# A change to a kernel

A Trainium2 kernel in raw Bass. Each change is traced through the code before it is run; then its result is given, and at the end why.

## The inputs

From the reference program:

~~~python
D_MODEL = 1024
BATCH = 1
SEQ = 512
DEPTH = 1
MIX_WIDTH = D_MODEL
SGU_WIDTH = MIX_WIDTH // 2
SGU_HEADS = 4
SGU_HEAD_DIM = SGU_WIDTH // SGU_HEADS
SGU_CHUNK = 128
RET_WIDTH = MIX_WIDTH - SGU_WIDTH
RET_HEADS = 4
RET_HEAD_DIM = RET_WIDTH // RET_HEADS
RET_CHUNK = 128
ROPE_BASE = 10000.0
IN_WIDTH = 2 * SGU_WIDTH + 4 * RET_WIDTH
IN_SPLITS = (SGU_WIDTH, 2 * SGU_WIDTH, 2 * SGU_WIDTH + RET_WIDTH,
             2 * SGU_WIDTH + 2 * RET_WIDTH, 2 * SGU_WIDTH + 3 * RET_WIDTH)
PEER_HEADS = 8
PEER_N_KEYS = 128
PEER_N_EXPERTS = PEER_N_KEYS * PEER_N_KEYS
PEER_TOPK = 16
PEER_QUERY_DIM = 256
PEER_KEY_DIM = PEER_QUERY_DIM // 2
PEER_TOKEN_BLOCK = 128
LN_EPS = 1e-5
GN_EPS = 1e-5
DEEPNORM_ALPHA = (2.0 * DEPTH) ** 0.25
DEEPNORM_BETA = (8.0 * DEPTH) ** -0.25
kernel_name = "hybrid_sgu_retention_peer_deepnorm"
_drawn_inputs = setup_inputs
def setup_inputs(seed: int = 0) -> dict:
    key = jax.random.key(seed)
    ks = jax.random.split(key, 20)
    f32 = jnp.float32
    nrm = lambda k, shape, scale: jax.random.normal(k, shape, f32) * scale
    base_decay = jnp.asarray(np.log(2.0 ** (5.0 + np.arange(RET_HEADS)) - 1.0), f32)
    return {
        "x": jax.random.normal(ks[0], (BATCH, SEQ, D_MODEL), f32),
        "w_in": nrm(ks[1], (DEPTH, D_MODEL, IN_WIDTH), D_MODEL ** -0.5),
        "sgu_ln_w": 1.0 + nrm(ks[2], (DEPTH, SGU_WIDTH), 0.02),
        "sgu_ln_b": nrm(ks[3], (DEPTH, SGU_WIDTH), 0.02),
        "sgu_w_s": nrm(ks[4], (DEPTH, SGU_HEADS, SGU_CHUNK, SGU_CHUNK), SGU_CHUNK ** -0.5),
        "sgu_b": 1.0 + nrm(ks[5], (DEPTH, SGU_HEADS, SGU_CHUNK), 0.02),
        "ret_decay_fwd": base_decay[None] + nrm(ks[6], (DEPTH, RET_HEADS), 0.05),
        "ret_decay_bwd": base_decay[None] + nrm(ks[7], (DEPTH, RET_HEADS), 0.05),
        "ret_gn_w": 1.0 + nrm(ks[8], (DEPTH, RET_WIDTH), 0.02),
        "w_out": nrm(ks[9], (DEPTH, MIX_WIDTH, D_MODEL), DEEPNORM_BETA * MIX_WIDTH ** -0.5),
        "ln1_w": 1.0 + nrm(ks[10], (DEPTH, D_MODEL), 0.02),
        "ln1_b": nrm(ks[11], (DEPTH, D_MODEL), 0.02),
        "peer_w_q": nrm(ks[12], (DEPTH, D_MODEL, PEER_HEADS * PEER_QUERY_DIM), D_MODEL ** -0.5),
        "peer_sub_keys": nrm(ks[13], (DEPTH, PEER_HEADS, 2, PEER_N_KEYS, PEER_KEY_DIM), PEER_KEY_DIM ** -0.5),
        "peer_u": nrm(ks[14], (DEPTH, PEER_N_EXPERTS, D_MODEL), D_MODEL ** -0.5),
        "peer_v": nrm(ks[15], (DEPTH, PEER_N_EXPERTS, D_MODEL), DEEPNORM_BETA),
        "ln2_w": 1.0 + nrm(ks[16], (DEPTH, D_MODEL), 0.02),
        "ln2_b": nrm(ks[17], (DEPTH, D_MODEL), 0.02),
    }
def setup_inputs(seed=0):
    import zlib
    import numpy as np
    out = dict(_drawn_inputs(seed))
    spreads = {}
    factors = {'sgu_ln_w': 3.209,
     'sgu_ln_b': 3.275,
     'sgu_b': 3.139,
     'ret_gn_w': 3.358,
     'ln2_w': 2.855,
     'ln2_b': 2.874}
    for name, (base, spread) in spreads.items():
        noise = np.random.default_rng([zlib.crc32(name.encode()), seed]).standard_normal(out[name].shape)
        drawn = base * np.exp(spread * noise) if base else spread * noise
        out[name] = __import__('jax').numpy.asarray(drawn.astype(out[name].dtype))
    for name, factor in factors.items():
        out[name] = (out[name] * factor).astype(out[name].dtype)
    return out
~~~

## The kernel

This version passes the check below. Parts that the changes do not touch are left out, as marked.

~~~python
import numpy as np
import concourse.bass as bass
from concourse import mybir
from contextlib import ExitStack
P = 128
SEQ, D = 512, 1024
NT = SEQ // P
KC = D // P
GW = 512
HEADS = 4
PH, TOPK, NK = 8, 16, 128
RING = 8
TILE0 = 4
GATHERED = 2
GUNITS = GATHERED * PH
DENSE = (NT - GATHERED) * P
HALF = NK // 2
DRING = 4
FILL = list(range(16, HALF)) + list(range(16))
HEAD_ORDER = list(range(TILE0, PH)) + list(range(TILE0))
ALPHA = 2.0 ** 0.25
EPS = 1e-5
SCALE = float(P) ** -0.5
STRIP = 2 * SEQ - P
NEG = -3.0e38
GV, GU, GQ, GK, GRV, GG = range(6)
GROUP_COL = {GV: 512, GU: 0, GQ: 1024, GK: 1536, GRV: 2048, GG: 2560}
WRING = 4
WPART = 4
def static_jobs():
    jobs = []
    def add(kind, *arg, by):
        jobs.append((kind, arg, by))
    def split(g, *parts):
        for c in parts:
            jobs.append(("split", (g, c), None))
    def transposed(t):
        add("xT", t, 0, by="dve")
        add("xT", t, 1, by="dve")
# ... lines 40 to 71 left out
    def score(h):
        for m in range(NT):
            add("score", h, m, by="dve")
# ... lines 75 to 110 left out
    after = {(0, 4): (0,), (0, 14): (1,), (0, 26): (2,), (1, 6): (8,), (1, 14): (9,), (1, 22): (10,), (1, 30): (11,)}
    for r in range(2):
        for n in range(HALF // 2):
            add("act", r, n, by="act")
            for u in after.get((r, n), ()):
                jobs.append(("gelu", (u,), None))
        if r == 0:
            jobs.append(("gates", (), None))
            add("selT", 0, by="act")
            add("selT", 1, by="act")
        for n in range(DENSE // 8):
            add("gate", r, n, by="dve")
        for u in range(3, 8) if r == 0 else range(12, GUNITS):
# ... lines 124 to 128 left out
    for i, (kind, arg, by) in enumerate(jobs):
        if kind in ("split", "norm", "scale", "gelu", "gates", "expert"):
# ... lines 131 to 153 left out
def layer(nc, x, w_in, sgu_ln_w, sgu_ln_b, sgu_w_s, sgu_b, decay_fwd, decay_bwd, gn_w, w_out, ln1_w, ln1_b,
          w_q, sub_keys, peer_u, peer_v, ln2_w, ln2_b, rope, u_blocks, out):
    f32, i32 = mybir.dt.float32, mybir.dt.int32
    u32 = mybir.dt.uint32
    f32r = mybir.dt.float32r
    ALU, ACT = mybir.AluOpType, mybir.ActivationFunctionType
    AX = mybir.AxisListType
    JOBS, USED, FRONT = static_jobs()
    BANK = {(kind,) + arg: (b, n) for kind, arg, _, b, n in JOBS}
    ctx = ExitStack()
    with ctx:
        def sb(name, shape, dt=f32):
            return ctx.enter_context(nc.sbuf_tensor(name, shape, dt))
        def sem(name):
            return ctx.enter_context(nc.semaphore(name))
        def parts(name, shape):
            with nc.sbuf_tensor(name, shape, f32r) as view:
                return view
# ... lines 172 to 175 left out
        urow = [rows[:, s, :] for s in range(RING)]
        vrow = [rows[:, RING + s, :] for s in range(RING)]
        xlo = parts("x_lo", [P, NT * D])[:, :].rearrange("p (t k n) -> p t k n", t=NT, k=KC)
        xh = sb("xh", [P, NT * D])
        xhi = parts("x_hi", [P, KC * SEQ])[:, :].rearrange("p (k n) -> p k n", k=KC)
        xT = sb("xT", [P, KC, SEQ])
        def w_lo(g):
            return wparts[:, 2 * (g % 2), :, :]
        def w_hi(g):
            return wparts[:, 2 * (g % 2) + 1, :, :]
        def w_full(g):
            return wring[:, 2 * (g % 2), :, :]
# ... lines 188 to 192 left out
        S = pool_mem[:, 0:8192]
# ... lines 194 to 197 left out
        X = pool_mem[:, 4096:20480].rearrange("p (i n) -> p i n", i=HALF)
        lnp2 = S[:, 0:2048].rearrange("p (a n) -> p a n", a=2)
        S4 = S.rearrange("p (t q n) -> p t q n", t=NT, q=2 * PH)
        rv = S[:, 0:2048].rearrange("p (t n) -> p t n", t=NT)
        gate = S[:, 2048:4096].rearrange("p (t n) -> p t n", t=NT)
# ... lines 203 to 211 left out
        acc_rows = [y[:, t * D:(t + 1) * D] for t in range(GATHERED)]
# ... lines 213 to 222 left out
        ohj = y[:, 3072:4096].rearrange("p (b t n) -> p b t n", b=2, t=4)
        ohi = sb("ohi", [P, 2, 4, HALF])
        work = sb("work", [P, 768])
        ident = sb("ident", [P, P])
        iota = sb("iota", [P, NK])
# ... lines 228 to 231 left out
        top = sb("top", [P, 2, TOPK])
        topi = sb("topi", [P, 2, TOPK], u32)
        topf = sb("topf", [P, 2, TOPK])
        pos = sb("pos", [P, TOPK], u32)
        posab = sb("posab", [P, 2, TOPK], u32)
        posf = sb("posf", [P, 2, TOPK])
        pick = sb("pick", [P, 2, TOPK])
        best = sb("best", [P, GUNITS, TOPK])
        idx = sb("idx", [P, GUNITS, TOPK], i32)
        negmax = sb("negmax", [P, GUNITS])
        esum = sb("esum", [P, GUNITS])
        rsum = sb("rsum", [P, GUNITS])
        dots = sb("dots", [P, GUNITS, TOPK])
        wgt = sb("wgt", [P, GUNITS, TOPK])
        sel = sb("sel", [P, 2, 2, PH, TOPK])
        bestd = sb("bestd", [P, 2 * PH, TOPK])
        gated = sb("gated", [P, 2 * PH, TOPK])
        dsum = sb("dsum", [P, 2 * PH])
        selT = sb("selT", [P, 3, DENSE])
        ps = ctx.enter_context(nc.psum_tensor("ps", [P, 8, 512], f32))
        acc = [ps[:, 2 * k:2 * k + 2, :].rearrange("p a n -> p (a n)") for k in range(2)]
        full = [sem(f"bank_full{b}") for b in range(8)]
        free = [sem(f"bank_free{b}") for b in range(8)]
# ... lines 255 to 280 left out
        s_idx = sem("indices_ready")
        s_u = [sem(f"urow_gathered{s}") for s in range(RING)]
        s_v = [sem(f"vrow_gathered{s}") for s in range(RING)]
        s_dot, s_gel, s_vadd = sem("dots_done"), sem("gelu_ready"), sem("vrows_added")
# ... lines 285 to 287 left out
        s_gates, s_selT = sem("gates_ready"), sem("selT_ready")
        s_oh, s_ohd = sem("onehot_ready"), sem("onehot_used")
        s_act, s_wgtd = sem("dense_gelu_ready"), sem("dense_weights_ready")
# ... lines 291 to 297 left out
        def w_low(engine, g, c):
            ks = slice(c * KC // WPART, (c + 1) * KC // WPART)
            return engine.tensor_tensor(w_lo(g)[:, ks, :], w_full(g)[:, ks, :], w_hi(g)[:, ks, :].bitcast(f32),
                                        ALU.subtract)
# ... lines 302 to 304 left out
            def load_group(g, parts=range(WPART)):
                if g >= 2:
                    sp.wait_ge(s_wdone, g - 1)
                c0, n = GROUP_COL[g], KC // WPART
                for c in parts:
                    sp.dma_start(w_full(g)[:, c * n:(c + 1) * n, :], w_in3[:, c * n:(c + 1) * n, c0:c0 + GW]
                                 ).then_inc(s_w[g % 2][c], 16)
            def load_x(t):
                sp.dma_start(xh[:, t * D:(t + 1) * D], x[0, t * P:(t + 1) * P, :]).then_inc(s_x[t], 16)
# ... lines 314 to 372 left out
        def _(pool):
            nc.gpsimd.memset(ident[:], 0.0).then_inc(s_const, 1)
            nc.gpsimd.iota(iota[:], pattern=[[1, NK]], base=0, channel_multiplier=0,
                           allow_small_or_imprecise_dtypes=True).then_inc(s_const, 1)
            pool.wait_ge(s_const, 2)
            nc.gpsimd.affine_select(out=ident[:], in_=ident[:], compare_op=ALU.not_equal, fill=1.0, base=0,
                                    pattern=[[-1, P]], channel_multiplier=1).then_inc(s_const, 1)
            for g in range(GU, GG + 1):
                for c in range(WPART):
                    pool.wait_ge(s_whi, WPART * g + c + 1)
                    w_low(nc.gpsimd, g, c).then_inc(s_wlo, 1)
                if g == GK:
                    pool.wait_ge(s_mix, HEADS)
                    nc.gpsimd.iota(ahead, pattern=[[1, STRIP]], base=-(SEQ - P), channel_multiplier=-1,
                                   allow_small_or_imprecise_dtypes=True).then_inc(s_const, 1)
            pool.wait_ge(s_gain, 64)
            for t in range(NT):
                pool.wait_ge(s_gate, t + 1)
                nc.gpsimd.tensor_tensor(gate[:, t, :], gate[:, t, :], gains[:, 2, :], ALU.mult).then_inc(s_gg, 1)
            pool.wait_ge(s_gg, NT)
            for h in range(HEADS):
                pool.wait_ge(s_norm, h + 1)
                o = rnorm[:, h, :].rearrange("p (c n) -> p c n", c=NT)
                nc.gpsimd.tensor_tensor(o, o, gate[:, :, h * P:(h + 1) * P], ALU.mult).then_inc(s_rn, 1)
            pool.wait_ge(s_rT, HEADS)
            def gather_u(n):
                u, e = divmod(n, TOPK)
                if e == 0:
                    pool.wait_ge(s_idx, u + 1)
                if n >= RING:
                    pool.wait_ge(s_dot, n - RING + 1)
                nc.gpsimd.indirect_dma_start(urow[n % RING], None, peer_u2,
                                             bass.IndirectOffsetOnAxis(ap=idx[:, u, e:e + 1], axis=0)
                                             ).then_inc(s_u[n % RING], 16)
            def gather_v(n):
                u, e = divmod(n, TOPK)
                if n == 0:
                    pool.wait_ge(s_wdone, 8)
                if n >= RING:
                    pool.wait_ge(s_vadd, n - RING + 1)
                nc.gpsimd.indirect_dma_start(vrow[n % RING], None, peer_v2,
                                             bass.IndirectOffsetOnAxis(ap=idx[:, u, e:e + 1], axis=0)
                                             ).then_inc(s_v[n % RING], 16)
            lag = 2 * TOPK
            for n in range(GUNITS * TOPK + lag):
                if n < GUNITS * TOPK:
                    gather_u(n)
                if n >= lag:
                    gather_v(n - lag)
        @block.scalar
        def _(act):
            A = nc.scalar
            def copy(dst, src):
                return A.activation(dst, src, ACT.Copy)
            def exps(u):
                act.wait_ge(s_best, u + 1)
                A.activation(best[:, u, :], best[:, u, :], ACT.Exp, bias=negmax[:, u:u + 1],
                             accum_out=esum[:, u:u + 1]).then_inc(s_exp, 1)
            act.wait_ge(s_const, 3)
            A.activation(dots[:, 0, 0:1], ident[:, 0:1], ACT.Gelu)
            for kind, arg, by, b, n in JOBS:
# ... lines 434 to 438 left out
                if kind == "gelu":
                    u = arg[0]
                    exps(u)
                    act.wait_ge(s_dot, TOPK * (u + 1))
                    A.activation(dots[:, u, :], dots[:, u, :], ACT.Gelu).then_inc(s_gel, 1)
                    continue
                if kind == "gates":
                    act.wait_ge(s_off, 1)
                    A.activation(gated[:], gated[:], ACT.Exp).then_inc(s_dexp, 1)
                    continue
                if kind == "split":
                    g, c = arg
                    ks = slice(c * KC // WPART, (c + 1) * KC // WPART)
                    act.wait_ge(s_w[g % 2][c], 16 * (g // 2 + 1))
                    copy(w_hi(g)[:, ks, :], w_full(g)[:, ks, :]).then_inc(s_whi, 1)
                    continue
                if by != "act" and kind != "xT":
                    continue
                act.wait_ge(full[b], n + 1)
                bank = ps[:, b, :]
                bank4 = bank.rearrange("p (c n) -> p c n", c=4)
                if kind == "xT":
                    t, half = arg
                    copy(xhi[:, 4 * half:4 * half + 4, t * P:(t + 1) * P], bank4).then_inc(s_xhi, 1)
                elif kind == "gv":
                    A.activation(vln[:, arg[0], :], bank, ACT.Gelu).then_inc(free[b], 1)
                    A.drain().then_inc(s_gv, 1)
                elif kind == "wsT":
                    copy(wsT[:], bank4).then_inc(free[b], 1)
# ... lines 468 to 514 left out
                elif kind == "act":
                    r, n_ = arg
                    i = FILL[2 * n_] if r == 0 else 2 * n_
                    if i == 0 and r == 0:
                        act.wait_ge(s_chosen, 2 * PH)
                    if i == 48 and r == 0:
                        act.wait_ge(s_h, 2 * NT)
                    A.activation(X[:, i:i + 2, :], bank.rearrange("p (i n) -> p i n", i=2), ACT.Gelu
                                 ).then_inc(free[b], 1)
                    if n_ == HALF // 2 - 1:
                        A.drain().then_inc(s_act, 1)
                elif kind == "selT":
                    a = arg[0]
                    copy(selT[:, :, a * P:(a + 1) * P], bank4[:, 0:3, :]).then_inc(free[b], 1)
                    A.drain().then_inc(s_selT, 1)
            for t in range(GATHERED):
                for half in range(2):
                    act.wait_ge(s_ln2, 2 * t + half + 1)
                    c = half * 512
                    act.dma_start(out3[:, t, c:c + 512], acc_rows[t][:, c:c + 512]).then_inc(s_out, 16)
        @block.vector
        def _(dve):
            V = nc.vector
            fence = V.drain
            def rstd(var, n, post=None):
                v, r, a = nw[:, 0, 0:n], nw[:, 3, 0:n], nw[:, 1, 0:n]
                if n == 1:
# ... lines 542 to 563 left out
            def layer_norm(z, w, b, done=None, known=0):
                width = z.shape[-1]
                n = width // 512
                for i in range(known, n):
                    V.bn_stats(st[:, i, :], z[:, i * 512:(i + 1) * 512])
                fence()
                V.bn_aggr(mv[:, 0, :], st[:, 0:n, :].rearrange("p a b -> p (a b)"))
                r = rstd(mv[:, 0, 1:2], 1)
                for i in range(n):
                    c = slice(i * 512, (i + 1) * 512)
                    V.scalar_tensor_tensor(z[:, c], z[:, c], mv[:, 0, 0:1], w[:, c], ALU.subtract, ALU.mult)
                    fence()
                    last = V.scalar_tensor_tensor(z[:, c], z[:, c], r, b[:, c], ALU.mult, ALU.add)
                    if done is not None and i < n - 1:
                        last.then_inc(done, 1)
                return last
# ... lines 580 to 701 left out
            def residual(t, half):
                b, n = BANK["out", t, half]
                if half == 0:
                    dve.wait_ge(s_x[t], 32)
                dve.wait_ge(full[b], n + 1)
                z = xh[:, t * D + half * 512:t * D + half * 512 + 512]
                V.scalar_tensor_tensor(z, z, ALPHA, ps[:, b, :], ALU.mult, ALU.add).then_inc(free[b], 1)
            def first_norm(t, known=0):
                fence()
                layer_norm(xh[:, t * D:(t + 1) * D], lnp[:, 0, :], lnp[:, 1, :], s_h, known).then_inc(s_h, 1)
            def top16(src, values, index, spare):
                V.max(values[:, 0:8], src)
                fence()
                V.max_index(index[:, 0:8], values[:, 0:8], src)
                V.match_replace(spare, values[:, 0:8], src, NEG)
                fence()
                V.max(values[:, 8:16], spare)
                fence()
                V.max_index(index[:, 8:16], values[:, 8:16], spare)
            def choose(scores, values, chosen):
                eq = work[:, 0:512]
                cand = work[:, 0:256]
                spare = work[:, 512:768]
                for p in range(2):
                    top16(scores[:, p, :], top[:, p, :], topi[:, p, :], spare[:, p * NK:(p + 1) * NK])
                fence()
                V.tensor_copy(topf[:], topi[:])
                a = top[:, 0, :].unsqueeze(2).broadcast_to([P, TOPK, TOPK])
                bb = top[:, 1, :].unsqueeze(1).broadcast_to([P, TOPK, TOPK])
                V.tensor_tensor(cand.rearrange("p (a b) -> p a b", a=TOPK), a, bb, ALU.add)
                fence()
                top16(cand, values, pos[:], spare)
                fence()
                V.tensor_scalar(posab[:, 0, :], pos[:], 4, None, ALU.logical_shift_right)
                V.tensor_scalar(posab[:, 1, :], pos[:], 15, None, ALU.bitwise_and)
                fence()
                V.tensor_copy(posf[:], posab[:])
                fence()
                for p in range(2):
                    e3 = eq[:, p * 256:(p + 1) * 256].rearrange("p (k a) -> p k a", a=TOPK)
                    V.tensor_tensor(e3, posf[:, p, :].unsqueeze(2).broadcast_to([P, TOPK, TOPK]),
                                    iota[:, 0:TOPK].unsqueeze(1).broadcast_to([P, TOPK, TOPK]), ALU.is_equal)
                fence()
                for p in range(2):
                    e3 = eq[:, p * 256:(p + 1) * 256].rearrange("p (k a) -> p k a", a=TOPK)
                    V.tensor_tensor(e3, e3, topf[:, p, :].unsqueeze(1).broadcast_to([P, TOPK, TOPK]), ALU.mult)
                fence()
                V.tensor_reduce(chosen, eq.rearrange("p (q k a) -> p q k a", q=2, a=TOPK), AX.X, ALU.add)
                fence()
            def choose_gathered(u):
                t, h = divmod(u, PH)
                if t == 0 and h < TILE0:
                    dve.wait_ge(s_sc0, h + 1)
                elif t == 0:
                    dve.wait_ge(s_sc, 2 * (h - TILE0) + 2)
                else:
                    dve.wait_ge(s_sc, 2 * PH)
                choose(S4[:, t, 2 * h:2 * h + 2, :], best[:, u, :], pick[:])
                V.scalar_tensor_tensor(idx[:, u, :], pick[:, 0, :], float(NK), pick[:, 1, :],
                                       ALU.mult, ALU.add).then_inc(s_idx, 1)
                V.tensor_scalar(negmax[:, u:u + 1], best[:, u, 0:1], -1.0, None, ALU.mult).then_inc(s_best, 1)
                fence()
            def choose_dense(n):
                i, a = divmod(n, 2)
                h = HEAD_ORDER[i]
                dve.wait_ge(s_sc, 2 * i + 2)
                choose(S4[:, GATHERED + a, 2 * h:2 * h + 2, :], bestd[:, a * PH + h, :], sel[:, a, :, h, :])
                fence().then_inc(s_chosen, 1)
            def dense_offsets():
                V.tensor_tensor(gated[:], bestd[:], bestd[:, :, 0:1].broadcast_to([P, 2 * PH, TOPK]),
                                ALU.subtract).then_inc(s_off, 1)
            def dense_gates():
                dve.wait_ge(s_dexp, 1)
                V.tensor_reduce(dsum[:], gated[:], AX.X, ALU.add)
                fence()
                V.reciprocal(dsum[:], dsum[:])
                fence()
                V.tensor_tensor(gated[:], gated[:], dsum[:].unsqueeze(2).broadcast_to([P, 2 * PH, TOPK]),
                                ALU.mult).then_inc(s_gates, 1)
            def products(u, e0, e1):
                t = u // PH
                for e in range(e0, e1):
                    n = TOPK * u + e
                    dve.wait_ge(s_u[n % RING], 16 * (1 + n // RING))
                    V.tensor_tensor_reduce(out=urow[n % RING], in0=urow[n % RING], in1=xh[:, t * D:(t + 1) * D],
                                           scale=1.0, scalar=0.0, op0=ALU.mult, op1=ALU.add,
                                           accum_out=dots[:, u, e:e + 1]).then_inc(s_dot, 1)
            def weights(u):
                dve.wait_ge(s_exp, u + 1)
                V.reciprocal(rsum[:, u:u + 1], esum[:, u:u + 1])
                fence()
                dve.wait_ge(s_gel, u + 1)
                V.scalar_tensor_tensor(wgt[:, u, :], dots[:, u, :], rsum[:, u:u + 1], best[:, u, :],
                                       ALU.mult, ALU.mult)
                fence()
            def add_rows(u, e0, e1):
                t = u // PH
                if u == 0 and e0 == 0:
                    dve.wait_ge(s_y, GATHERED)
                for e in range(e0, e1):
                    n = TOPK * u + e
                    dve.wait_ge(s_v[n % RING], 16 * (1 + n // RING))
                    V.scalar_tensor_tensor(acc_rows[t], vrow[n % RING], wgt[:, u, e:e + 1], acc_rows[t],
                                           ALU.mult, ALU.add).then_inc(s_vadd, 1)
                    fence()
            def onehots(r, n, q):
                g = r * (DENSE // 8) + n
                if q == 0 and g:
                    dve.wait_ge(s_ohd, g)
                if q == 1 and g:
                    b, used_ = BANK["gate", (g - 1) // (DENSE // 8), (g - 1) % (DENSE // 8)]
                    dve.wait_ge(full[b], used_ + 1)
                t0 = 8 * n + 4 * q
                def spread(row, width):
                    return selT[:, row, t0:t0 + 4].unsqueeze(2).broadcast_to([P, 4, width])
                V.tensor_tensor(ohi[:, q], spread(0, HALF),
                                iota[:, r * HALF:(r + 1) * HALF].unsqueeze(1).broadcast_to([P, 4, HALF]),
                                ALU.is_equal)
                V.tensor_tensor(ohj[:, q], spread(1, NK), iota[:].unsqueeze(1).broadcast_to([P, 4, NK]),
                                ALU.is_equal)
                fence()
                V.tensor_tensor(ohi[:, q], ohi[:, q], spread(2, HALF), ALU.mult)
                fence().then_inc(s_oh, 1)
            def dense_weights(r, n):
                b, used_ = BANK["gate", r, n]
                dve.wait_ge(full[b], used_ + 1)
                x3 = X[:, :, 8 * n:8 * n + 8]
                V.tensor_tensor(x3, ps[:, b, :].rearrange("p (t i) -> p i t", t=8), x3, ALU.mult).then_inc(free[b], 1)
            def gate_round(r):
                if r == 0:
                    dve.wait_ge(s_selT, 2)
                for n in range(DENSE // 8):
                    onehots(r, n, 0)
                    onehots(r, n, 1)
                    if n == 1:
                        dve.wait_ge(s_act, r + 1)
                    if n:
                        dense_weights(r, n - 1)
                dense_weights(r, DENSE // 8 - 1)
                fence().then_inc(s_wgtd, 1)
            def finish(z):
                return layer_norm(z, lnp2[:, 0, :], lnp2[:, 1, :], s_ln2)
# ... lines 844 to 859 left out
            choose_gathered(1)
            chooses = [5, 5, 6]
            for u in range(GUNITS):
                products(u, 0, TOPK // 2)
                if u >= 2:
                    weights(u - 2)
                    add_rows(u - 2, 0, TOPK // 2)
                if u + 2 < GUNITS:
                    choose_gathered(u + 2)
                if u < len(chooses):
                    for n in range(sum(chooses[:u]), sum(chooses[:u + 1])):
                        choose_dense(n)
                    if u == len(chooses) - 1:
                        dense_offsets()
                products(u, TOPK // 2, TOPK)
                if u == len(chooses) - 1:
                    dense_gates()
                if u >= 2:
                    add_rows(u - 2, TOPK // 2, TOPK)
                if u == 3:
                    gate_round(0)
                if u == 11:
                    gate_round(1)
                if u == 12:
                    dve.wait_ge(s_ln, 64)
                    finish(acc_rows[0]).then_inc(s_ln2, 1)
                    fence()
            for u in range(GUNITS - 2, GUNITS):
                weights(u)
                add_rows(u, 0, TOPK)
            finish(acc_rows[1]).then_inc(s_ln2, 1)
            fence()
            dve.wait_ge(s_vdone, 1)
# ... lines 893 to 902 left out
        def _(pe):
            T = nc.tensor
            def product(dst, lhs, rhs, n):
                for i in range(n):
                    last = T.matmul(dst, lhs(i), rhs(i), start=(i == 0), stop=(i == n - 1))
                return last
# ... lines 909 to 924 left out
            def project_tokens(dst, g, t):
                return project(dst, g, t == 0, lambda x_, k: x_[:, t, k, :], lambda w_, k: w_[:, k, :])
            def group(half):
                pe.wait_ge(s_wo[half], 16)
                return wring[:, 2 + half, :, :]
            xhi4 = xhi.rearrange("p k (t n) -> p t k n", t=NT)
            def block_of(r, n):
                b_ = 2 * HALF * r + n
                pe.wait_ge(s_blk[b_ % DRING], 16 * (1 + b_ // DRING))
                return dring[b_ % DRING]
            pe.wait_ge(s_const, 3)
            for kind, arg, by, b, n in JOBS:
# ... lines 937 to 1083 left out
                elif kind == "act":
                    r, n_ = arg
                    for q in range(2):
                        cols = block_of(r, 2 * n_ + q).rearrange("p (k n) -> p k n", k=KC)
                        last = product(bank[:, q * DENSE:(q + 1) * DENSE], lambda k: cols[:, k, :],
                                       lambda k: hT[:, 1, k, :], KC)
                        T.drain().then_inc(s_blkd, 1)
                elif kind == "selT":
                    a = arg[0]
                    pe.wait_ge(s_gates, 1)
                    T.transpose(bank4[:, 0, :], sel[:, a, 0].rearrange("p h k -> p (h k)"), ident[:])
# ... lines 1095 to 1097 left out
                elif kind == "gate":
                    r, n_ = arg
                    for q in range(2):
                        pe.wait_ge(s_oh, 2 * (r * (DENSE // 8) + n_) + q + 1)
# ... lines 1102 to 1105 left out
                        if q == 0:
                            last.then_inc(s_ohd, 1)
                last.then_inc(full[b], 1)
                if kind == "query0" or (kind == "query" and arg[1] == 1):
                    T.drain().then_inc(s_wqd, 1)
                if used:
                    T.drain().then_inc(s_wdone, 1)
                if kind == "out" and arg == (NT - 1, 1):
                    T.drain().then_inc(s_wdone, 2)
# ... lines 1115 to 1117 left out
_INS = ["x", "w_in", "sgu_ln_w", "sgu_ln_b", "sgu_w_s", "sgu_b", "ret_decay_fwd", "ret_decay_bwd", "ret_gn_w",
        "w_out", "ln1_w", "ln1_b", "peer_w_q", "peer_sub_keys", "peer_u", "peer_v", "ln2_w", "ln2_b"]
def kernel(**inputs):
# ... lines 1121 to 1126 left out
    for name in _INS:
        a = _np.ascontiguousarray(inputs[name])
        arrays[f"in_{name}_dram"] = a
        args.append(nc.dram_tensor(f"in_{name}_dram", a.shape, _mybir.dt.from_np(a.dtype), kind="ExternalInput").ap())
# ... lines 1131 to 1136 left out
    args.append(nc.dram_tensor("rope_dram", table.shape, _mybir.dt.float32, kind="ExternalInput").ap())
    blocks = _np.ascontiguousarray(inputs["peer_u"][0].reshape(NK, NK, KC, P).transpose(0, 3, 2, 1))
    arrays["u_blocks_dram"] = blocks
    args.append(nc.dram_tensor("u_blocks_dram", blocks.shape, _mybir.dt.float32, kind="ExternalInput").ap())
    out = nc.dram_tensor("out_dram", (1, SEQ, D), _mybir.dt.float32, kind="ExternalOutput").ap()
# ... lines 1142 to 1145 left out
~~~

## The check

Each version is built for the chip and then run in the instruction-level simulator with its race detector on. The run must end, and the outputs must be finite and agree with the reference within bounds. A version can fail by a data race, a semaphore race, a deadlock, NaN or inf, wrong values, a read of memory that it has not written, or a refusal by the build. The simulator fills memory that was never written with NaN and refuses most reads of bytes that still belong to an earlier tile. The race detector takes semaphore waits and drains, with what follows from them, as order. Queue order serves between TensorE's matmuls and transposes, except in the row-tile case below; on another engine it does not order a compute instruction's write after an earlier compute instruction's read, whatever the distance. It also counts as data races, when nothing orders them, two engines on one PSUM bank and 32-partition quadrant, reads included; two matmuls from different row tiles of one tiling mode into one bank and quadrant; and two Pool instructions in which different Q7 cores both read or both write the same 16 partitions, the cores being counted from each operand's start partition. A wait on an engine's compute instruction covers its earlier compute instructions. Most reads of SBUF or PSUM bytes last written under another tensor's name are refused, padding included.

## Change 1, to the kernel above

~~~diff
--- before.py
+++ after.py
@@ -17,6 +17,21 @@
 HALF = NK // 2
 DRING = 4
 FILL = list(range(16, HALF)) + list(range(16))
+ROWS = GUNITS * TOPK
+GROUPS = DENSE // 8
+LAG = 2 * TOPK
+ROUND_ROW = (84, 211)
+def chosen_before(n):
+    units = []
+    if n == 0:
+        units.append(1)
+    if n % TOPK == 2 and n // TOPK + 2 < GUNITS:
+        units.append(n // TOPK + 2)
+    if n % 4 == 0 and n // 4 < DENSE // P * PH:
+        units.append(GUNITS + n // 4)
+    return units
+CHOICES = [0] + [c for n in range(ROWS) for c in chosen_before(n)]
+ORDER = {c: k for k, c in enumerate(CHOICES)}
 HEAD_ORDER = list(range(TILE0, PH)) + list(range(TILE0))
 ALPHA = 2.0 ** 0.25
 EPS = 1e-5
@@ -108,19 +123,23 @@
             add("keys", n - 1, 1, by="act")
     add("keys", PH - 1, 0, by="act")
     add("keys", PH - 1, 1, by="act")
-    after = {(0, 4): (0,), (0, 14): (1,), (0, 26): (2,), (1, 6): (8,), (1, 14): (9,), (1, 22): (10,), (1, 30): (11,)}
+    during = {(0, 2): 0, (0, 7): 1, (0, 16): 2, (0, 24): 3, (0, 30): 4, (1, 8): 10, (1, 18): 11, (1, 28): 12}
+    within = {(0, 14): 5, (0, 30): 6, (1, 15): 13, (1, 30): 14}
     for r in range(2):
         for n in range(HALF // 2):
             add("act", r, n, by="act")
-            for u in after.get((r, n), ()):
-                jobs.append(("gelu", (u,), None))
+            if (r, n) in during:
+                jobs.append(("gelu", (during[r, n],), None))
+            if (r, n) == (0, 26):
+                jobs.append(("gates", (), None))
         if r == 0:
-            jobs.append(("gates", (), None))
             add("selT", 0, by="act")
             add("selT", 1, by="act")
-        for n in range(DENSE // 8):
+        for n in range(GROUPS):
             add("gate", r, n, by="dve")
-        for u in range(3, 8) if r == 0 else range(12, GUNITS):
+            if (r, n) in within:
+                jobs.append(("gelu", (within[r, n],), None))
+        for u in (7, 8, 9) if r == 0 else (15,):
             jobs.append(("gelu", (u,), None))
         for n in range(HALF):
             jobs.append(("expert", (r, n), None))
@@ -222,7 +241,8 @@
         dring = [wr[:, :], y[:, 2048:3072], xT1[:, 0:1024], xT1[:, 1024:2048]]
         ohj = y[:, 3072:4096].rearrange("p (b t n) -> p b t n", b=2, t=4)
         ohi = sb("ohi", [P, 2, 4, HALF])
-        work = sb("work", [P, 768])
+        work = sb("work", [P, 512])
+        eq = sb("eq", [P, 512])
         ident = sb("ident", [P, P])
         iota = sb("iota", [P, NK])
         dec = sb("dec", [P, 10, 2 * HEADS])
@@ -230,10 +250,10 @@
         mv = sb("mv", [P, 8, 2])
         nw = sb("nw", [P, 4, 8])
         top = sb("top", [P, 2, TOPK])
-        topi = sb("topi", [P, 2, TOPK], u32)
+        topi = sb("topi", [P, 2, 2, TOPK], u32)
         topf = sb("topf", [P, 2, TOPK])
         pos = sb("pos", [P, TOPK], u32)
-        posab = sb("posab", [P, 2, TOPK], u32)
+        posab = sb("posab", [P, 2, 2, TOPK], u32)
         posf = sb("posf", [P, 2, TOPK])
         pick = sb("pick", [P, 2, TOPK])
         best = sb("best", [P, GUNITS, TOPK])
@@ -242,9 +262,8 @@
         esum = sb("esum", [P, GUNITS])
         rsum = sb("rsum", [P, GUNITS])
         dots = sb("dots", [P, GUNITS, TOPK])
-        wgt = sb("wgt", [P, GUNITS, TOPK])
+        wgt = sb("wgt", [P, 2, TOPK])
         sel = sb("sel", [P, 2, 2, PH, TOPK])
-        bestd = sb("bestd", [P, 2 * PH, TOPK])
         gated = sb("gated", [P, 2 * PH, TOPK])
         dsum = sb("dsum", [P, 2 * PH])
         selT = sb("selT", [P, 3, DENSE])
@@ -278,7 +297,8 @@
         s_qh, s_sc = sem("query_ready"), sem("key_scores_ready")
         s_qh0, s_sc0 = sem("query0_ready"), sem("key_scores0_ready")
         s_best, s_exp = sem("best_ready"), sem("exp_ready")
-        s_idx = sem("indices_ready")
+        s_pos, s_read = sem("positions_ready"), sem("positions_read")
+        s_tail, s_idx = sem("lookup_done"), sem("indices_ready")
         s_u = [sem(f"urow_gathered{s}") for s in range(RING)]
         s_v = [sem(f"vrow_gathered{s}") for s in range(RING)]
         s_dot, s_gel, s_vadd = sem("dots_done"), sem("gelu_ready"), sem("vrows_added")
@@ -286,7 +306,8 @@
         s_blkd = sem("block_used")
         s_chosen, s_off, s_dexp = sem("dense_chosen"), sem("offsets_ready"), sem("dense_exp_ready")
         s_gates, s_selT = sem("gates_ready"), sem("selT_ready")
-        s_oh, s_ohd = sem("onehot_ready"), sem("onehot_used")
+        s_oh, s_ohd = sem("gate_rows_ready"), sem("onehot_used")
+        s_dist, s_ohj = sem("distance_ready"), sem("onehot_ready")
         s_act, s_wgtd = sem("dense_gelu_ready"), sem("dense_weights_ready")
         s_vdone = sem("experts_added")
         s_ln2, s_out = sem("output_ready"), sem("output_stored")
@@ -413,12 +434,49 @@
                 nc.gpsimd.indirect_dma_start(vrow[n % RING], None, peer_v2,
                                              bass.IndirectOffsetOnAxis(ap=idx[:, u, e:e + 1], axis=0)
                                              ).then_inc(s_v[n % RING], 16)
-            lag = 2 * TOPK
-            for n in range(GUNITS * TOPK + lag):
-                if n < GUNITS * TOPK:
+            G = nc.gpsimd
+            def look_up(c):
+                k = ORDER[c]
+                slot = k % 2
+                pool.wait_ge(s_pos, k + 1)
+                G.tensor_copy(topf[:], topi[:, slot])
+                G.tensor_copy(posf[:], posab[:, slot])
+                G.drain().then_inc(s_read, 1)
+                e4 = eq[:, :].rearrange("p (q k a) -> p q k a", q=2, a=TOPK)
+                G.tensor_tensor(e4, posf[:].unsqueeze(3).broadcast_to([P, 2, TOPK, TOPK]),
+                                iota[:, 0:TOPK].unsqueeze(1).unsqueeze(1).broadcast_to([P, 2, TOPK, TOPK]), ALU.subtract)
+                G.drain()
+                G.tensor_scalar(eq[:, :], eq[:, :], 0.0, None, ALU.is_equal)
+                G.drain()
+                G.tensor_tensor(e4, e4, topf[:].unsqueeze(2).broadcast_to([P, 2, TOPK, TOPK]), ALU.mult)
+                for width in (8, 4, 2):
+                    G.drain()
+                    G.tensor_tensor(e4[:, :, :, 0:width], e4[:, :, :, 0:width], e4[:, :, :, width:2 * width], ALU.add)
+                G.drain()
+                if c < GUNITS:
+                    G.tensor_tensor(pick[:], e4[:, :, :, 0], e4[:, :, :, 1], ALU.add)
+                    G.drain()
+                    G.tensor_scalar(pick[:, 0, :], pick[:, 0, :], float(NK), None, ALU.mult)
+                    G.drain()
+                    G.tensor_tensor(pick[:, 0, :], pick[:, 0, :], pick[:, 1, :], ALU.add)
+                    G.drain()
+                    G.tensor_copy(idx[:, c, :], pick[:, 0, :]).then_inc(s_idx, 1)
+                else:
+                    i, a = divmod(c - GUNITS, 2)
+                    G.tensor_tensor(sel[:, a, :, HEAD_ORDER[i], :], e4[:, :, :, 0], e4[:, :, :, 1],
+                                    ALU.add).then_inc(s_tail, 1)
+            look_up(0)
+            for n in range(ROWS + LAG):
+                if n < ROWS:
                     gather_u(n)
-                if n >= lag:
-                    gather_v(n - lag)
+                if n >= LAG:
+                    gather_v(n - LAG)
+                if n == RING - 1:
+                    look_up(1)
+                if n > RING:
+                    for c in chosen_before(n - RING - 1):
+                        if c != 1:
+                            look_up(c)
         @block.scalar
         def _(act):
             A = nc.scalar
@@ -451,6 +509,22 @@
                     ks = slice(c * KC // WPART, (c + 1) * KC // WPART)
                     act.wait_ge(s_w[g % 2][c], 16 * (g // 2 + 1))
                     copy(w_hi(g)[:, ks, :], w_full(g)[:, ks, :]).then_inc(s_whi, 1)
+                    continue
+                if kind == "gate":
+                    r, n = arg
+                    g = r * GROUPS + n
+                    for q in range(2):
+                        if q == 0 and g:
+                            act.wait_ge(s_ohd, g)
+                        if q == 1 and g:
+                            b_, used_ = BANK["gate", (g - 1) // GROUPS, (g - 1) % GROUPS]
+                            act.wait_ge(full[b_], used_ + 1)
+                        for j in range(4):
+                            t = 8 * n + 4 * q + j
+                            last = A.activation(ohj[:, q, j, :], iota[:], ACT.Abs, bias=selT[:, 1, t:t + 1])
+                        last.then_inc(s_dist, 1)
+                        act.wait_ge(s_dist, 2 * g + q + 1)
+                        A.activation(ohj[:, q], ohj[:, q], ACT.Relu, bias=1.0, scale=-1.0).then_inc(s_ohj, 1)
                     continue
                 if by != "act" and kind != "xT":
                     continue
@@ -525,7 +599,9 @@
                         A.drain().then_inc(s_act, 1)
                 elif kind == "selT":
                     a = arg[0]
-                    copy(selT[:, :, a * P:(a + 1) * P], bank4[:, 0:3, :]).then_inc(free[b], 1)
+                    copy(selT[:, 0, a * P:(a + 1) * P], bank4[:, 0, :])
+                    A.activation(selT[:, 1, a * P:(a + 1) * P], bank4[:, 1, :], ACT.Copy, scale=-1.0)
+                    copy(selT[:, 2, a * P:(a + 1) * P], bank4[:, 2, :]).then_inc(free[b], 1)
                     A.drain().then_inc(s_selT, 1)
             for t in range(GATHERED):
                 for half in range(2):
@@ -718,36 +794,24 @@
                 V.max(values[:, 8:16], spare)
                 fence()
                 V.max_index(index[:, 8:16], values[:, 8:16], spare)
-            def choose(scores, values, chosen):
-                eq = work[:, 0:512]
+            def choose(scores, values, c):
                 cand = work[:, 0:256]
-                spare = work[:, 512:768]
+                spare = work[:, 256:512]
+                k = ORDER[c]
+                slot = k % 2
+                if k >= 2:
+                    dve.wait_ge(s_read, k - 1)
                 for p in range(2):
-                    top16(scores[:, p, :], top[:, p, :], topi[:, p, :], spare[:, p * NK:(p + 1) * NK])
-                fence()
-                V.tensor_copy(topf[:], topi[:])
+                    top16(scores[:, p, :], top[:, p, :], topi[:, slot, p, :], spare[:, p * NK:(p + 1) * NK])
+                fence()
                 a = top[:, 0, :].unsqueeze(2).broadcast_to([P, TOPK, TOPK])
                 bb = top[:, 1, :].unsqueeze(1).broadcast_to([P, TOPK, TOPK])
                 V.tensor_tensor(cand.rearrange("p (a b) -> p a b", a=TOPK), a, bb, ALU.add)
                 fence()
                 top16(cand, values, pos[:], spare)
                 fence()
-                V.tensor_scalar(posab[:, 0, :], pos[:], 4, None, ALU.logical_shift_right)
-                V.tensor_scalar(posab[:, 1, :], pos[:], 15, None, ALU.bitwise_and)
-                fence()
-                V.tensor_copy(posf[:], posab[:])
-                fence()
-                for p in range(2):
-                    e3 = eq[:, p * 256:(p + 1) * 256].rearrange("p (k a) -> p k a", a=TOPK)
-                    V.tensor_tensor(e3, posf[:, p, :].unsqueeze(2).broadcast_to([P, TOPK, TOPK]),
-                                    iota[:, 0:TOPK].unsqueeze(1).broadcast_to([P, TOPK, TOPK]), ALU.is_equal)
-                fence()
-                for p in range(2):
-                    e3 = eq[:, p * 256:(p + 1) * 256].rearrange("p (k a) -> p k a", a=TOPK)
-                    V.tensor_tensor(e3, e3, topf[:, p, :].unsqueeze(1).broadcast_to([P, TOPK, TOPK]), ALU.mult)
-                fence()
-                V.tensor_reduce(chosen, eq.rearrange("p (q k a) -> p q k a", q=2, a=TOPK), AX.X, ALU.add)
-                fence()
+                V.tensor_scalar(posab[:, slot, 0, :], pos[:], 4, None, ALU.logical_shift_right)
+                V.tensor_scalar(posab[:, slot, 1, :], pos[:], 15, None, ALU.bitwise_and).then_inc(s_pos, 1)
             def choose_gathered(u):
                 t, h = divmod(u, PH)
                 if t == 0 and h < TILE0:
@@ -756,19 +820,18 @@
                     dve.wait_ge(s_sc, 2 * (h - TILE0) + 2)
                 else:
                     dve.wait_ge(s_sc, 2 * PH)
-                choose(S4[:, t, 2 * h:2 * h + 2, :], best[:, u, :], pick[:])
-                V.scalar_tensor_tensor(idx[:, u, :], pick[:, 0, :], float(NK), pick[:, 1, :],
-                                       ALU.mult, ALU.add).then_inc(s_idx, 1)
+                choose(S4[:, t, 2 * h:2 * h + 2, :], best[:, u, :], u)
                 V.tensor_scalar(negmax[:, u:u + 1], best[:, u, 0:1], -1.0, None, ALU.mult).then_inc(s_best, 1)
-                fence()
             def choose_dense(n):
                 i, a = divmod(n, 2)
                 h = HEAD_ORDER[i]
                 dve.wait_ge(s_sc, 2 * i + 2)
-                choose(S4[:, GATHERED + a, 2 * h:2 * h + 2, :], bestd[:, a * PH + h, :], sel[:, a, :, h, :])
+                choose(S4[:, GATHERED + a, 2 * h:2 * h + 2, :], gated[:, a * PH + h, :], GUNITS + n)
                 fence().then_inc(s_chosen, 1)
             def dense_offsets():
-                V.tensor_tensor(gated[:], bestd[:], bestd[:, :, 0:1].broadcast_to([P, 2 * PH, TOPK]),
+                V.tensor_copy(dsum[:], gated[:, :, 0])
+                fence()
+                V.tensor_tensor(gated[:], gated[:], dsum[:].unsqueeze(2).broadcast_to([P, 2 * PH, TOPK]),
                                 ALU.subtract).then_inc(s_off, 1)
             def dense_gates():
                 dve.wait_ge(s_dexp, 1)
@@ -778,67 +841,51 @@
                 fence()
                 V.tensor_tensor(gated[:], gated[:], dsum[:].unsqueeze(2).broadcast_to([P, 2 * PH, TOPK]),
                                 ALU.mult).then_inc(s_gates, 1)
-            def products(u, e0, e1):
-                t = u // PH
-                for e in range(e0, e1):
-                    n = TOPK * u + e
-                    dve.wait_ge(s_u[n % RING], 16 * (1 + n // RING))
-                    V.tensor_tensor_reduce(out=urow[n % RING], in0=urow[n % RING], in1=xh[:, t * D:(t + 1) * D],
-                                           scale=1.0, scalar=0.0, op0=ALU.mult, op1=ALU.add,
-                                           accum_out=dots[:, u, e:e + 1]).then_inc(s_dot, 1)
+            def product_row(n):
+                u, e = divmod(n, TOPK)
+                dve.wait_ge(s_u[n % RING], 16 * (1 + n // RING))
+                V.tensor_tensor_reduce(out=urow[n % RING], in0=urow[n % RING],
+                                       in1=xh[:, u // PH * D:(u // PH + 1) * D], scale=1.0, scalar=0.0,
+                                       op0=ALU.mult, op1=ALU.add, accum_out=dots[:, u, e:e + 1]).then_inc(s_dot, 1)
             def weights(u):
                 dve.wait_ge(s_exp, u + 1)
                 V.reciprocal(rsum[:, u:u + 1], esum[:, u:u + 1])
                 fence()
                 dve.wait_ge(s_gel, u + 1)
-                V.scalar_tensor_tensor(wgt[:, u, :], dots[:, u, :], rsum[:, u:u + 1], best[:, u, :],
+                V.scalar_tensor_tensor(wgt[:, u % 2, :], dots[:, u, :], rsum[:, u:u + 1], best[:, u, :],
                                        ALU.mult, ALU.mult)
                 fence()
-            def add_rows(u, e0, e1):
+            def add_row(n):
+                u, e = divmod(n, TOPK)
                 t = u // PH
-                if u == 0 and e0 == 0:
+                if n == 0:
                     dve.wait_ge(s_y, GATHERED)
-                for e in range(e0, e1):
-                    n = TOPK * u + e
-                    dve.wait_ge(s_v[n % RING], 16 * (1 + n // RING))
-                    V.scalar_tensor_tensor(acc_rows[t], vrow[n % RING], wgt[:, u, e:e + 1], acc_rows[t],
-                                           ALU.mult, ALU.add).then_inc(s_vadd, 1)
-                    fence()
-            def onehots(r, n, q):
-                g = r * (DENSE // 8) + n
-                if q == 0 and g:
-                    dve.wait_ge(s_ohd, g)
-                if q == 1 and g:
-                    b, used_ = BANK["gate", (g - 1) // (DENSE // 8), (g - 1) % (DENSE // 8)]
-                    dve.wait_ge(full[b], used_ + 1)
-                t0 = 8 * n + 4 * q
-                def spread(row, width):
-                    return selT[:, row, t0:t0 + 4].unsqueeze(2).broadcast_to([P, 4, width])
-                V.tensor_tensor(ohi[:, q], spread(0, HALF),
-                                iota[:, r * HALF:(r + 1) * HALF].unsqueeze(1).broadcast_to([P, 4, HALF]),
-                                ALU.is_equal)
-                V.tensor_tensor(ohj[:, q], spread(1, NK), iota[:].unsqueeze(1).broadcast_to([P, 4, NK]),
-                                ALU.is_equal)
-                fence()
-                V.tensor_tensor(ohi[:, q], ohi[:, q], spread(2, HALF), ALU.mult)
-                fence().then_inc(s_oh, 1)
+                if e == 0:
+                    weights(u)
+                dve.wait_ge(s_v[n % RING], 16 * (1 + n // RING))
+                V.scalar_tensor_tensor(acc_rows[t], vrow[n % RING], wgt[:, u % 2, e:e + 1], acc_rows[t],
+                                       ALU.mult, ALU.add).then_inc(s_vadd, 1)
+                fence()
+            def gate_rows(r, n):
+                g = r * GROUPS + n
+                for q in range(2):
+                    if q == 0 and g:
+                        dve.wait_ge(s_ohd, g)
+                    if q == 1 and g:
+                        b, used_ = BANK["gate", (g - 1) // GROUPS, (g - 1) % GROUPS]
+                        dve.wait_ge(full[b], used_ + 1)
+                    for j in range(4):
+                        t = 8 * n + 4 * q + j
+                        V.tensor_scalar(ohi[:, q, j, :], iota[:, r * HALF:(r + 1) * HALF], selT[:, 0, t:t + 1],
+                                        selT[:, 2, t:t + 1], ALU.is_equal, ALU.mult)
+                    fence().then_inc(s_oh, 1)
             def dense_weights(r, n):
                 b, used_ = BANK["gate", r, n]
                 dve.wait_ge(full[b], used_ + 1)
+                if n == 0:
+                    dve.wait_ge(s_act, r + 1)
                 x3 = X[:, :, 8 * n:8 * n + 8]
                 V.tensor_tensor(x3, ps[:, b, :].rearrange("p (t i) -> p i t", t=8), x3, ALU.mult).then_inc(free[b], 1)
-            def gate_round(r):
-                if r == 0:
-                    dve.wait_ge(s_selT, 2)
-                for n in range(DENSE // 8):
-                    onehots(r, n, 0)
-                    onehots(r, n, 1)
-                    if n == 1:
-                        dve.wait_ge(s_act, r + 1)
-                    if n:
-                        dense_weights(r, n - 1)
-                dense_weights(r, DENSE // 8 - 1)
-                fence().then_inc(s_wgtd, 1)
             def finish(z):
                 return layer_norm(z, lnp2[:, 0, :], lnp2[:, 1, :], s_ln2)
             dve.wait_ge(s_ln, 32)
@@ -857,36 +904,34 @@
             residual(3, 0)
             residual(3, 1)
             first_norm(3)
-            choose_gathered(1)
-            chooses = [5, 5, 6]
-            for u in range(GUNITS):
-                products(u, 0, TOPK // 2)
-                if u >= 2:
-                    weights(u - 2)
-                    add_rows(u - 2, 0, TOPK // 2)
-                if u + 2 < GUNITS:
-                    choose_gathered(u + 2)
-                if u < len(chooses):
-                    for n in range(sum(chooses[:u]), sum(chooses[:u + 1])):
-                        choose_dense(n)
-                    if u == len(chooses) - 1:
-                        dense_offsets()
-                products(u, TOPK // 2, TOPK)
-                if u == len(chooses) - 1:
+            for n in range(ROWS + LAG):
+                for c in chosen_before(n) if n < ROWS else ():
+                    if c < GUNITS:
+                        choose_gathered(c)
+                    else:
+                        choose_dense(c - GUNITS)
+                if n == 64:
+                    dense_offsets()
+                if n == 68:
                     dense_gates()
-                if u >= 2:
-                    add_rows(u - 2, TOPK // 2, TOPK)
-                if u == 3:
-                    gate_round(0)
-                if u == 11:
-                    gate_round(1)
-                if u == 12:
+                for r in range(2):
+                    g = n - ROUND_ROW[r]
+                    if g == 0 and r == 0:
+                        dve.wait_ge(s_selT, 2)
+                    if 0 <= g < GROUPS:
+                        gate_rows(r, g)
+                    if 0 < g <= GROUPS:
+                        dense_weights(r, g - 1)
+                    if g == GROUPS:
+                        fence().then_inc(s_wgtd, 1)
+                if n < ROWS:
+                    product_row(n)
+                if n >= LAG:
+                    add_row(n - LAG)
+                if n == PH * TOPK + LAG:
                     dve.wait_ge(s_ln, 64)
                     finish(acc_rows[0]).then_inc(s_ln2, 1)
                     fence()
-            for u in range(GUNITS - 2, GUNITS):
-                weights(u)
-                add_rows(u, 0, TOPK)
             finish(acc_rows[1]).then_inc(s_ln2, 1)
             fence()
             dve.wait_ge(s_vdone, 1)
@@ -1091,6 +1136,7 @@
                 elif kind == "selT":
                     a = arg[0]
                     pe.wait_ge(s_gates, 1)
+                    pe.wait_ge(s_tail, 2 * PH)
                     T.transpose(bank4[:, 0, :], sel[:, a, 0].rearrange("p h k -> p (h k)"), ident[:])
                     T.transpose(bank4[:, 1, :], sel[:, a, 1].rearrange("p h k -> p (h k)"), ident[:])
                     last = T.transpose(bank4[:, 2, :], gated[:, a * PH:(a + 1) * PH, :].rearrange("p h k -> p (h k)"),
@@ -1098,7 +1144,8 @@
                 elif kind == "gate":
                     r, n_ = arg
                     for q in range(2):
-                        pe.wait_ge(s_oh, 2 * (r * (DENSE // 8) + n_) + q + 1)
+                        pe.wait_ge(s_oh, 2 * (r * GROUPS + n_) + q + 1)
+                        pe.wait_ge(s_ohj, 2 * (r * GROUPS + n_) + q + 1)
                         for j in range(4):
                             t = 4 * q + j
                             last = T.matmul(bank[:, t * HALF:(t + 1) * HALF], ohj[:, q, j, :], ohi[:, q, j, :],
~~~

### Trace

1. Hunks in order.
 - Constants: `ROWS`=256, `GROUPS`=32, `LAG`=32, `ROUND_ROW`=(84, 211); `CHOICES`/`ORDER` give 32 choices a serial k.
 - `static_jobs`: gelu jobs move among act and gate jobs; `gates` moves to after act (0,26).
 - Buffers: `work` 768→512; new `eq`; `topi`, `posab` gain two slots; `wgt` becomes two slots; `bestd` goes.
 - Semaphores: `s_pos`, `s_read`, `s_tail`, `s_dist`, `s_ohj` added.
 - Pool: `look_up` takes over the index match and writes `idx` and `sel`.
 - ACT: builds `ohj` by Abs and Relu; `selT` row 1 is negated.
 - DVE: `choose` shortened; dense values go to `gated`; rows, gates and finish share one loop.
 - PE: waits on `s_tail` and `s_ohj`.

2. Space, per partition: eq +2048, work −1024, topi and posab +128 each, wgt −896, bestd −1024: net −640 bytes. Not a risk. `work[:, 512:768]` no longer exists; whether left-out lines use it is not visible. `choose` itself now uses only columns 0:512.

3. Does Pool consume choices in the order DVE produces them? DVE: 0 (its call lies in left-out lines), then row 0: 1, 16; row 2: 2; row 4: 17; row 8: 18. Pool: `look_up(0)`, at n=7 `look_up(1)`, at n=9 `chosen_before(0)` without 1 gives 16, n=11 gives 2, n=13 gives 17. Same order. The last gathered choice, 15, is at row 210, Pool n=219, inside 288 trips. Gathered units appear as 0,1,2,…, so `s_idx` = u+1 means unit u. Closed.

4. Slot reuse: choice k writes slot k%2 after `dve.wait_ge(s_read, k - 1)`. Look-up j raises `s_read` to j+1, so k−1 means look-up k−2 has read its slot, on a drain. Can this wait lock? Look-up of row m stands at Pool n=m+9, behind `gather_u(m+9)`, needing `s_dot` m+2, and `gather_v(m-23)`, needing `s_vadd` m−30. DVE at row r has r dots and r−32 adds, so r ≥ m+2 suffices. Row 4 (k=4) needs choice 16, m=0. Row 2 (k=3) needs `look_up(1)` at n=7, with no dot needed. Row 8 (k=5) needs m=2. Later pairs are at least 4 apart. No cycle.

5. Hazards inside `look_up`. `topf` and `posf` are written before a drain; each later step on `eq` or `pick` has a `G.drain()` between. The next look-up's `topf` write follows drains after the multiply that read it; its `e4` write follows its own drain, past the previous final read of `e4`. `idx` carries `s_idx`, which Pool itself awaits before the gather. All operands are SBUF from partition 0, so the cores keep their own partitions. Shapes [P,2,16,16] agree. Arithmetic: equality mask times `topf`, halved 8,4,2,1; then first×128 plus second, exact in fp32, copied to i32. Right values.

6. DVE `choose` without its tail: cand is 0:256, spare 256:512, with fences between each producer and consumer. The p=0/1 spare halves are disjoint, and a fence precedes the second `top16`. `pos` is read by two unfenced shifts, but the next write of `pos` comes after several fences. `s_pos` on the second shift covers earlier DVE writes. The lost final fence in `choose_gathered` leaves only `negmax`, whose reader waits on `s_best`. Nothing left unordered.

7. `gated` in place: sixteen fenced dense choices end at row 60; at n=64 `dsum` copies column 0, fence, subtract, `s_off`. At n=68 the reduce overwrites `dsum`, which the subtract read: is that ordered? `dve.wait_ge(s_dexp, 1)` follows ACT's Exp, which awaited `s_off` from the subtract. Ordered. PE reads `sel` after `s_tail` 16: all sixteen dense look-ups, the last at Pool n=69, needing 62 dots. DVE stops for `s_selT` only at row 84. Reachable.

8. ACT one-hots. Bias is −j, so Abs gives |iota−j|, and Relu(1−d) gives 1 at d=0, else 0. `bias=1.0` is an immediate form the Trainium skill allows. `selT` was written by ACT itself, with `A.drain()` between. Within a group the fourth Abs raises `s_dist`, ACT awaits 2g+q+1, then Relu. Trip g=0: 1, 2; g=17: 35, 36; g=63: 127, 128. Overwrite of `ohj[:,0]` waits `s_ohd` g; `ohj[:,1]` waits `full` of group g−1. PE awaits both `s_oh` and `s_ohj` at the same count. The `y` columns' earlier users precede `selT`, which came through PE after `s_gates`. Reads and writes are ordered.

9. `gate_rows`: two fp32 pointer scalars, is_equal then mult, all in SBUF. `ohi` slots follow the same PE waits. `dense_weights(r,0)` keeps the `s_act` wait. Trips g=0 to 32 fall at rows 84–116 and 211–243, and `s_wgtd` is raised at g=32.

10. gelu placement against DVE, round 0. gelu 0 to 4 need dots 16,32,48,64,80, while `weights(u)` stops at n=16u+32. `act` (0,24) needs `s_chosen` 16 at row 60; gelu 1 (row 48) is already done. `gates` needs n=64, where `weights(2)` uses gelu 2 from (0,16). gelu 4 needs row 79, before `weights(3)` at row 80, given by (0,24). After gate 14, gelu 5 needs 96 dots: ACT gate 14 implies `gate_rows(13)`, row 97, so 97 dots. Gate 30 implies row 113, and gelu 6 needs 112. gelu 9 needs 160, before `weights(9)` at 176.

11. Round 1: gelu 10, 11, 12 need 176, 192, 208, and DVE stops at 192, 208, 224 for them. Gate 15 implies row 225, gelu 13 needs 224. Gate 30 implies row 240, gelu 14 needs exactly 240 and rows 0..239 are done. gelu 15 needs 256, `weights(15)` is at 272. Units rise in order, so `s_exp` and `s_gel` counts hold.

12. `wgt[:, u % 2]`: unit u−2's rows are each fenced before `weights(u)` writes. Closed by `fence()` in `add_row`.

13. `finish(acc_rows[0])` now runs at n=160, before round 1, where the old code ran it after `gate_round(1)`. Adds 0..127 end at n=159 with a fence, so the data is ready. `dve.wait_ge(s_ln, 64)` is met by SP loads in left-out lines; were they issued only after most round-1 blocks, DVE would stop at row 161, gelu 10 would starve and the blocks would stall. The printed lines do not show that position. The region it loads, `S[0:2048]`, is the tile of token 0, last read by choice 7 at row 82, so an early load is possible.

14. Forecast. No printed access or wait fails. The riskiest new access is DVE rewriting `topi`/`posab` slots under Pool, closed by `dve.wait_ge(s_read, k - 1)`. What remains is the unseen place of the second `s_ln` load, where a deadlock is possible, and unseen users of `work`. The version is expected to pass.

Verdict before the run: it passes the check (chance of passing: 77 in 100).

### Result

The version passed the check. It also gave the right result on a Trainium2 chip.

## Why change 1 passed

A near version deadlocked:

~~~text
DeadlockException: Deadlock detected!
simulate(): machine quiescent with 8 timeline(s) still parked — deadlock:
  Core 0: DVE waits for ACT, ACT waits for DVE.
  Core 0: DVE is stuck at I-6478 (TensorReduce, kernel.py:837): dense_exp_ready (Sem205) is 0 and must be >= 1. ACT I-3806 (Activation, kernel.py:504) would add 1, but comes 4 instructions after I-3801, where ACT is stuck.
  Core 0: ACT is stuck at I-3801 (Activation, kernel.py:500): dots_done (Sem195) is 68 and must be >= 80. DVE I-13419 (ISA, kernel.py:846) would add 1, but comes 6 instructions after I-6478, where DVE is stuck; 187 more instructions would add to it.
[cut]
~~~

From that version to this one:

~~~diff
--- before.py
+++ after.py
@@ -125,5 +125,5 @@
     add("keys", PH - 1, 1, by="act")
     during = {(0, 2): 0, (0, 7): 1, (0, 16): 2, (0, 24): 3, (0, 30): 4, (1, 8): 10, (1, 18): 11, (1, 28): 12}
-    within = {(0, 8): 5, (0, 26): 6, (1, 14): 13, (1, 30): 14}
+    within = {(0, 14): 5, (0, 30): 6, (1, 15): 13, (1, 30): 14}
     for r in range(2):
         for n in range(HALF // 2):
@@ -131,6 +131,7 @@
             if (r, n) in during:
                 jobs.append(("gelu", (during[r, n],), None))
+            if (r, n) == (0, 26):
+                jobs.append(("gates", (), None))
         if r == 0:
-            jobs.append(("gates", (), None))
             add("selT", 0, by="act")
             add("selT", 1, by="act")
~~~

The change could most easily break in ACT's job order. DVE stops at `n == 68` in `dense_gates`, on `dve.wait_ge(s_dexp, 1)`, before `product_row(68)`. Rows 0..67 have then raised `s_dot` to 68. ACT must therefore reach the `gates` Exp without needing more than 68 dots.

`if (r, n) == (0, 26)` puts it after gelu 3 (64 dots) and before gelu 4 at `(0, 30)` (80 dots). The Exp needs only `s_off`, raised at row 64.

The near version left `gates` after the whole act loop, behind gelu 4. Its message shows that cycle: `dots_done` is 68 and must be 80, while `dense_exp_ready` is 0. The 188 missing increments (1 + 187) are rows 68..255.

The other hunk matters too (not run). With gelu 5 after gate 8, ACT would wait for 96 dots before building gate 9. DVE's `gate_rows(0, 10)` waits for `s_ohd` 10, which PE raises only after gate 9's one-hots, so DVE would stop at row 94 with 94 dots. After gate 14, DVE can reach row 100, enough for 96.

The deciding rule comes from the code and the message: ACT and DVE each take their instructions in order, so a wait blocks everything behind it.

The trace in hindsight. The forecast was right. Step 10 decided most of it: its counts for gelu 0 to 9 recount correctly. It left the closest point open, though: it placed `gates` at `n=64` and never set DVE's stop at row 68 against gelu 4's 80 dots. Step 14 then named the `topi`/`posab` slots as the riskiest access, and step 4 closes those.

Step 13 is false in "DVE would stop at row 161": `finish` runs in trip `n == PH * TOPK + LAG` = 160, after `product_row(160)`, so the stop would be in row 160 with 161 dots. Its doubt about the second `s_ln` load rested on left-out lines, as did step 2's about other users of `work`. The passing run settles both for the simulator.

To carry over. When work moves between in-order queues that wait on each other, take each stop of one engine, count the increments it has made by then, and check that the other engine needs no more than that in any wait ahead of the instruction that releases it.
